# LayerNorm mean sum on GpSimd: split of the conv tile loads into an early and a late group, with the accumulation reordered to match

A Trainium2 kernel in raw Bass, reviewed for correctness before it was run.

## The reference

~~~python
import math
import jax, jax.numpy as jnp
from jax import lax
import numpy as np
D_MODEL = 1024
BATCH = 1
SEQ = 1024
DEPTH = 1
D_SSM = D_MODEL
SSM_GROUP = 16
N_SSM_GROUPS = D_SSM // SSM_GROUP
SSM_STATE = 64
DT_MIN = 1e-3
DT_MAX = 1e-1
D_CONV = D_MODEL
CONV_WIDTH = 31
D_FF = ((8 * D_MODEL // 3 + 127) // 128) * 128
FFN_RESIDUAL_SCALE = 0.5
D_IN_PROJ = D_SSM + 2 * D_CONV + 2 * D_MODEL
RMS_EPS = 1e-6
LN_EPS = 1e-5
kernel_name = "macaron_s5_conformer_gated_hybrid"
def rms_norm(x, g):
    xf = x.astype(jnp.float32)
    y = xf * lax.rsqrt(jnp.mean(xf * xf, axis=-1, keepdims=True) + RMS_EPS)
    return (y * g.astype(jnp.float32)).astype(x.dtype)
def layer_norm(x, g, b):
    xf = x.astype(jnp.float32)
    mu = jnp.mean(xf, axis=-1, keepdims=True)
    xc = xf - mu
    var = jnp.mean(xc * xc, axis=-1, keepdims=True)
    y = xc * lax.rsqrt(var + LN_EPS) * g.astype(jnp.float32) + b.astype(jnp.float32)
    return y.astype(x.dtype)
def swiglu_ffn(h, w_up, w_down):
    gate, up = jnp.split(h @ w_up, 2, axis=-1)
    return (jax.nn.silu(gate) * up) @ w_down
def _ssm_combine(left, right):
    a1r, a1i, b1r, b1i = left
    a2r, a2i, b2r, b2i = right
    ar = a2r * a1r - a2i * a1i
    ai = a2r * a1i + a2i * a1r
    br = a2r * b1r - a2i * b1i + b2r
    bi = a2r * b1i + a2i * b1r + b2i
    return (ar, ai, br, bi)
def s5_ssm(u, a_re, a_im, log_dt, b_re, b_im, c_re, c_im, d_skip):
    f32 = jnp.float32
    bsz, seq, _ = u.shape
    ug = u.astype(f32).reshape(bsz, seq, N_SSM_GROUPS, SSM_GROUP)
    dt = jnp.exp(log_dt.astype(f32))[:, None]
    ar = a_re.astype(f32)
    ai = a_im.astype(f32)
    mag = jnp.exp(dt * ar)
    abar_re = mag * jnp.cos(dt * ai)
    abar_im = mag * jnp.sin(dt * ai)
    den = ar * ar + ai * ai
    nr = abar_re - 1.0
    ni = abar_im
    f_re = (nr * ar + ni * ai) / den
    f_im = (ni * ar - nr * ai) / den
    br_ = b_re.astype(f32)
    bi_ = b_im.astype(f32)
    bb_re = f_re[..., None] * br_ - f_im[..., None] * bi_
    bb_im = f_re[..., None] * bi_ + f_im[..., None] * br_
    bu_re = jnp.einsum('blgi,gpi->blgp', ug, bb_re)
    bu_im = jnp.einsum('blgi,gpi->blgp', ug, bb_im)
    a_seq_re = jnp.broadcast_to(abar_re[None, None], (1, seq, N_SSM_GROUPS, SSM_STATE))
    a_seq_im = jnp.broadcast_to(abar_im[None, None], (1, seq, N_SSM_GROUPS, SSM_STATE))
    _, _, s_re, s_im = lax.associative_scan(
        _ssm_combine, (a_seq_re, a_seq_im, bu_re, bu_im), axis=1)
    y = (jnp.einsum('blgp,gop->blgo', s_re, c_re.astype(f32))
         - jnp.einsum('blgp,gop->blgo', s_im, c_im.astype(f32)))
    y = y.reshape(bsz, seq, D_SSM) + d_skip.astype(f32) * u.astype(f32)
    return y.astype(u.dtype)
def conformer_conv(v, w_dw, b_dw, ln_g, ln_b, w_pw):
    val, gate = jnp.split(v, 2, axis=-1)
    z = val * jax.nn.sigmoid(gate)
    z = lax.conv_general_dilated(
        z, w_dw, window_strides=(1,), padding=[(CONV_WIDTH - 1, 0)],
        dimension_numbers=('NWC', 'WIO', 'NWC'),
        feature_group_count=D_CONV) + b_dw
    z = jax.nn.silu(layer_norm(z, ln_g, ln_b))
    return z @ w_pw
def setup_inputs(seed: int = 0) -> dict:
    key = jax.random.key(seed)
    ks = jax.random.split(key, 25)
    f32 = jnp.float32
    def nrm(k, shape, scale):
        return jax.random.normal(k, shape, f32) * scale
    def gain(k, shape):
        return 1.0 + 0.02 * jax.random.normal(k, shape, f32)
    n_idx = jnp.arange(SSM_STATE, dtype=f32)
    a_re = -0.5 + 0.01 * jax.random.normal(ks[6], (DEPTH, N_SSM_GROUPS, SSM_STATE), f32)
    a_im = math.pi * n_idx + 0.01 * jax.random.normal(ks[7], (DEPTH, N_SSM_GROUPS, SSM_STATE), f32)
    log_dt = jax.random.uniform(ks[8], (DEPTH, N_SSM_GROUPS), f32,
                                minval=math.log(DT_MIN), maxval=math.log(DT_MAX))
    cplx = math.sqrt(0.5)
    return {
        "x": jax.random.normal(ks[0], (BATCH, SEQ, D_MODEL), f32),
        "norm_ffn1_g": gain(ks[1], (DEPTH, D_MODEL)),
        "w_ffn1_up": nrm(ks[2], (DEPTH, D_MODEL, 2 * D_FF), D_MODEL ** -0.5),
        "w_ffn1_down": nrm(ks[3], (DEPTH, D_FF, D_MODEL), D_FF ** -0.5),
        "norm_mix_g": gain(ks[4], (DEPTH, D_MODEL)),
        "w_in": nrm(ks[5], (DEPTH, D_MODEL, D_IN_PROJ), D_MODEL ** -0.5),
        "ssm_a_re": a_re,
        "ssm_a_im": a_im,
        "ssm_log_dt": log_dt,
        "ssm_b_re": nrm(ks[9], (DEPTH, N_SSM_GROUPS, SSM_STATE, SSM_GROUP), cplx * SSM_GROUP ** -0.5),
        "ssm_b_im": nrm(ks[10], (DEPTH, N_SSM_GROUPS, SSM_STATE, SSM_GROUP), cplx * SSM_GROUP ** -0.5),
        "ssm_c_re": nrm(ks[11], (DEPTH, N_SSM_GROUPS, SSM_GROUP, SSM_STATE), cplx * SSM_STATE ** -0.5),
        "ssm_c_im": nrm(ks[12], (DEPTH, N_SSM_GROUPS, SSM_GROUP, SSM_STATE), cplx * SSM_STATE ** -0.5),
        "ssm_d": nrm(ks[13], (DEPTH, D_SSM), 1.0),
        "w_ssm_glu": nrm(ks[14], (DEPTH, D_SSM, 2 * D_MODEL), D_SSM ** -0.5),
        "conv_dw_w": nrm(ks[15], (DEPTH, CONV_WIDTH, 1, D_CONV), CONV_WIDTH ** -0.5),
        "conv_dw_b": nrm(ks[16], (DEPTH, D_CONV), 0.02),
        "conv_ln_g": gain(ks[17], (DEPTH, D_CONV)),
        "conv_ln_b": nrm(ks[18], (DEPTH, D_CONV), 0.02),
        "w_conv_pw": nrm(ks[19], (DEPTH, D_CONV, D_MODEL), D_CONV ** -0.5),
        "w_out": nrm(ks[20], (DEPTH, D_MODEL, D_MODEL), D_MODEL ** -0.5),
        "norm_ffn2_g": gain(ks[21], (DEPTH, D_MODEL)),
        "w_ffn2_up": nrm(ks[22], (DEPTH, D_MODEL, 2 * D_FF), D_MODEL ** -0.5),
        "w_ffn2_down": nrm(ks[23], (DEPTH, D_FF, D_MODEL), D_FF ** -0.5),
        "norm_final_g": gain(ks[24], (D_MODEL,)),
    }
def reference(x, norm_ffn1_g, w_ffn1_up, w_ffn1_down, norm_mix_g, w_in,
              ssm_a_re, ssm_a_im, ssm_log_dt, ssm_b_re, ssm_b_im, ssm_c_re, ssm_c_im,
              ssm_d, w_ssm_glu, conv_dw_w, conv_dw_b, conv_ln_g, conv_ln_b, w_conv_pw,
              w_out, norm_ffn2_g, w_ffn2_up, w_ffn2_down, norm_final_g):
    for l in range(DEPTH):
        h = rms_norm(x, norm_ffn1_g[l])
        x = x + FFN_RESIDUAL_SCALE * swiglu_ffn(h, w_ffn1_up[l], w_ffn1_down[l])
        h = rms_norm(x, norm_mix_g[l])
        proj = h @ w_in[l]
        u_ssm, v_conv, gate_logits = jnp.split(proj, [D_SSM, D_SSM + 2 * D_CONV], axis=-1)
        y_ssm = s5_ssm(u_ssm, ssm_a_re[l], ssm_a_im[l], ssm_log_dt[l], ssm_b_re[l],
                       ssm_b_im[l], ssm_c_re[l], ssm_c_im[l], ssm_d[l])
        glu_val, glu_gate = jnp.split(jax.nn.gelu(y_ssm) @ w_ssm_glu[l], 2, axis=-1)
        y_a = glu_val * jax.nn.sigmoid(glu_gate)
        y_b = conformer_conv(v_conv, conv_dw_w[l], conv_dw_b[l], conv_ln_g[l],
                             conv_ln_b[l], w_conv_pw[l])
        g_a, g_b = jnp.split(jax.nn.sigmoid(gate_logits), 2, axis=-1)
        x = x + (g_a * y_a + g_b * y_b) @ w_out[l]
        h = rms_norm(x, norm_ffn2_g[l])
        x = x + FFN_RESIDUAL_SCALE * swiglu_ffn(h, w_ffn2_up[l], w_ffn2_down[l])
    return rms_norm(x, norm_final_g)
_drawn_inputs = setup_inputs
def setup_inputs(seed=0):
    import zlib
    import numpy as np
    out = dict(_drawn_inputs(seed))
    spreads = {}
    factors = {'norm_ffn1_g': 6.062,
     'norm_mix_g': 27.988,
     'ssm_a_re': 64.0,
     'ssm_a_im': 42.112,
     'ssm_log_dt': 42.36,
     'ssm_b_re': 59.08,
     'ssm_b_im': 58.672,
     'ssm_c_re': 59.312,
     'ssm_c_im': 58.888,
     'conv_dw_b': 35.108,
     'conv_ln_g': 191.244,
     'conv_ln_b': 193.179,
     'norm_ffn2_g': 30.176,
     'norm_final_g': 23.205}
    for name, (base, spread) in spreads.items():
        noise = np.random.default_rng([zlib.crc32(name.encode()), seed]).standard_normal(out[name].shape)
        drawn = base * np.exp(spread * noise) if base else spread * noise
        out[name] = __import__('jax').numpy.asarray(drawn.astype(out[name].dtype))
    for name, factor in factors.items():
        out[name] = (out[name] * factor).astype(out[name].dtype)
    return out
~~~

## The kernel before

This version passed the check below.

Parts that the change does not touch are left out, as marked.

~~~python
from contextlib import ExitStack
import math
import numpy as np
import concourse.bass as bass
from concourse import mybir
from concourse.alu_op_type import AluOpType as ALU
F32 = mybir.dt.float32
F32R = mybir.dt.float32r
I32 = mybir.dt.int32
ACT = mybir.ActivationFunctionType
P = 128
D = 1024
L = 1024
KT = D // P
DFF = ((8 * D // 3 + 127) // 128) * 128
FT = DFF // P
FI = FT // 2
HW = 512
J = 8
C = L // J
SG = 16
NS = 64
NG = D // SG
GQ = P // SG
PR = GQ // 2
NP = NG // 2
TAPS = 31
PAD = 4
ZB = 2 * J - 1
RMS_EPS = 1e-6
LN_EPS = 1e-5
GELU_A = 0.044715
GELU_S = 2.0 * math.sqrt(2.0 / math.pi)
RINT = 12582912.0
RSQRT_SEED = 1597463007.0
T_BAR, T_BAI = 0, PR * J * SG
T_CAR = 2 * PR * J * SG
T_CAI = T_CAR + PR * (J + 1) * SG
T_COS = T_CAI + PR * (J + 1) * SG
T_SIN = T_COS + PR * C
T_M8 = T_SIN + PR * C
T_ALL = T_M8 + PR
# ... lines 43 to 59 left out
def build(nc, x, norm_ffn1_g, w_ffn1_up, w_ffn1_down, norm_mix_g, w_in, ssm_a_re, ssm_a_im, ssm_log_dt,
# ... lines 61 to 63 left out
    def sb(name, shape, dt=F32):
        return ctx.enter_context(nc.sbuf_tensor(name, shape, dt))
    def sem(name):
        return ctx.enter_context(nc.semaphore(name))
    def sems(name, n):
        return [sem(f"{name}{i}") for i in range(n)]
    def scratch(name, shape):
        return nc.dram_tensor(name, shape, F32).ap()
# ... lines 72 to 75 left out
    d_gelu = scratch("d_gelu", [KT, P, L])
    d_conv = scratch("d_conv", [KT, P, L])
    d_ga = scratch("d_ga", [KT, P, L])
    d_gb = scratch("d_gb", [KT, P, L])
    d_ma = scratch("d_ma", [KT, P, L])
    XT = sb("XT", [P, KT, L])
# ... lines 82 to 91 left out
    G = [sb(f"G{h}", [P, HW]) for h in range(2)]
    TAB = sb("TAB", [P, T_ALL])
    RT = sb("RT", [P, 2, PR, P])
    S = sb("S", [P, 2, PR, C + 1])
    TMP = sb("TMP", [P, 3, HW])
# ... lines 97 to 103 left out
    dq = sb("dq", [SG, GQ])
    xf = XT[:, :, :].rearrange("p k n -> p (k n)")
    Z = xf[:, 0:ZB * (PAD + C)].rearrange("p (b c) -> p b c", b=ZB)
    o = ZB * (PAD + C)
    CV, UY, UGf, YC, MTf, KKf = [xf[:, o + i * L:o + (i + 1) * L] for i in range(6)]
    UG = UGf.rearrange("p (g c) -> p g c", g=GQ)
    MT = MTf.rearrange("p (g n) -> p g n", g=GQ)
    KK = KKf.rearrange("p (g n) -> p g n", g=GQ)
    nrm = TAB[:, 0:6 * HW].rearrange("p (a n) -> p a n", a=6)
    SQ, RS, NV, NT = [nrm[:, 0, :], nrm[:, 1, :]], [nrm[:, 2, :], nrm[:, 3, :]], nrm[:, 4, :], nrm[:, 5, :]
    NRM_ROOM = {"nmx": (RS, NV, NT)}
# ... lines 115 to 122 left out
    CT = sf[:, 0:2 * NP * SG].rearrange("p (a r i) -> p a r i", a=2, i=SG)
    Cnat = [rt, sf[:, 0:L]]
    PW = tf[:, 0:2 * NP * (J + 1)].rearrange("p (a t r) -> p a t r", a=2, t=J + 1)
    E0 = 2 * NP * (J + 1)
    EE = tf[:, E0:E0 + 14 * NP].rearrange("p (a e r) -> p a e r", a=2, e=7)
# ... lines 128 to 142 left out
    BA = TAB[:, T_BAR:T_CAR].rearrange("p (a r n) -> p a r n", a=2, n=J * SG)
    CA = TAB[:, T_CAR:T_COS].rearrange("p (a r n) -> p a r n", a=2, n=(J + 1) * SG)
    COS, SIN = TAB[:, T_COS:T_SIN], TAB[:, T_SIN:T_M8]
    M8q = TAB[:, T_M8:T_ALL]
    NRM_ROOM["nf2"] = ([tf[:, 0:HW], tf[:, HW:L]], tf[:, L:L + HW], rt[:, 0:HW])
    GN = [G[0][:, :], G[1][:, :], rt[:, HW:L]]
    GAB = tf[:, 0:L]
    glb = [b[:, h * HW:(h + 1) * HW] for b in (TAB, KKf, rt) for h in range(2)]
    NB = len(glb)
    GBB = [TAB[:, L:2 * L], TAB[:, 2 * L:3 * L]]
    MAB = [rt, tf[:, 0:L]]
    SQ4 = [nrm[:, i, :] for i in range(4)]
    LS = [rt[:, 0:HW], rt[:, HW:L]]
# ... lines 156 to 158 left out
    GF = tf[:, 0:D]
    dwn = TAB[0:TAPS, 0:D]
    PU = [[ctx.enter_context(nc.psum_tensor(f"PU{h}{s}", [P, HW], F32)) for s in range(2)] for h in range(2)]
    PD = [ctx.enter_context(nc.psum_tensor(f"PD{b}", [P, HW], F32)) for b in range(4)]
    PUf = [PU[0][0], PU[0][1], PU[1][0], PU[1][1]]
    R_MIX = FT
    R_GLU = R_MIX + 2 * KT
    R_PW = R_GLU + KT
    R_OUT = R_PW + KT // 2
    R_FFN2 = R_OUT + KT // 2
    R_END = R_FFN2 + FT
    U_MIX, U_FFN2 = FT, FT + KT
    w_raw, w_hi, w_lo = sem("w_raw"), sem("w_hi"), sem("w_lo")
    d_raw, d_hi, d_lo = sem("d_raw"), sem("d_hi"), sem("d_lo")
    gu_full, gu_free = sems("gu_full", 2), sems("gu_free", 2)
    g_ready = sems("g_ready", 2)
    const = sem("const")
    passed = sem("passed")
    x_ld, x_full, x_evac = sems("x_ld", J), sem("x_full"), sems("x_evac", 2)
    x_sq, x_chain, x_diag = sem("x_sq"), sem("x_chain"), sem("x_diag")
    n_full, n_g, n_hi, n_lo = sem("n_full"), sem("n_g"), sem("n_hi"), sem("n_lo")
    gain_ld, gain_tr = sem("gain_ld"), sem("gain_tr")
    row_ld, row_bc, row_tr, par_in, vec_in = sem("row_ld"), sem("row_bc"), sem("row_tr"), sem("par_in"), sem("vec_in")
    c_ld, c_tr, c_in, b_ld = sem("c_ld"), sem("c_tr"), sem("c_in"), sem("b_ld")
    dw_ld, dw_tr, dw_in = sem("dw_ld"), sem("dw_tr"), sem("dw_in")
    par_chain, par_done = sem("par_chain"), sem("par_done")
    tab_chain, tab_saved = sem("tab_chain"), sem("tab_saved")
    norms = {n: {k: sem(f"{n}_{k}") for k in ("sq", "acc", "used", "chain", "hn", "hi", "lo")}
             for n in ("nmx", "nf2")}
    a_hi, a_lo = sems("a_hi", 2), sems("a_lo", 2)
    dn_full, dn_free = sem("dn_full"), sems("dn_free", 4)
    m = {k: sem("m_" + k) for k in (
        "x_saved ba_ld ca_ld rot_ld z_rep conv cv_saved u_full0 u_full1 u_sb u_saved ug_ld rt_tr rt k_full k_sb k_d "
        "mt_ld delta rot chain y_full y_sb y_saved yc_ld gel gelu gelu_sig gelu_saved ga_w g_saved0 g_saved1 "
        "wq mt_zero s_zero gchain dd").split()}
    l = {k: sem("l_" + k) for k in (
        "ld macc vacc sum_in mean cen chain sq var sig ln_sig aff").split()}
    b_ = {k: sem("b_" + k) for k in (
        "gl_hi gl_lo ga_ld t p_hi p_lo gb_ld m m2 m_hi m_lo xo_ld x fin_ld fin_tr fin_sb fin_sq fin_chain fin_out").split()}
    gl_ld, ma_saved, out_saved = sems("gl_ld", NB), sems("ma_saved", 2), sem("out_saved")
    block = ctx.enter_context(nc.Block())
    cols = lambda w: w[0].rearrange("(k p) n -> p k n", p=P)
    x_rows = x[0].rearrange("(c j) d -> j c d", j=J)
    out_rows = out[0].rearrange("(c j) d -> j c d", j=J)
    hs = [slice(0, HW), slice(HW, L)]
    f32 = lambda ap: ap.bitcast(F32)
    ORDER = {n: [(k, h) for h in range(2) for k in range(KT)] for n in ("nmx",)}
    ORDER["nf2"] = [(2 * p_ + a, h) for p_ in range(KT // 2) for h in range(2) for a in range(2)]
    FIN = [(b // 2, b % 2) for b in range(J)] + [(J // 2 + b % 4, b // 4) for b in range(J)]
    def added(name, n):
        return sum(k > 0 for k, h in ORDER[name][:n])
    def wait(eng, sem_, value):
        if not isinstance(value, int) or value > 0:
            eng.wait_ge(sem_, value)
    def alone(eng):
        eng.sem_inc(passed, 1)
    @block.sync
    def _(sp):
        for j in range(6):
            sp.dma_start(xs[j], x_rows[j]).then_inc(x_ld[j], 16)
        def load_pair(src, col0, col1, raw_free):
            if raw_free is not None:
                sp.wait_ge(w_lo, raw_free)
            sp.dma_start(Wraw[:, 0], src[:, :, bass.ds(col0, P)]).then_inc(w_raw, 16)
            sp.dma_start(Wraw[:, 1], src[:, :, bass.ds(col1, P)]).then_inc(w_raw, 16)
        def load_unit(dst, src, raw_free):
            if raw_free is not None:
                sp.wait_ge(d_lo, raw_free)
                alone(sp)
            sp.dma_start(dst, src).then_inc(d_raw, 16)
# ... lines 229 to 259 left out
        for h in range(2):
            sp.dma_start(d_x[:, :, hs[h]].rearrange("k p n -> p k n"), XT[:, :, hs[h]]).then_inc(m["x_saved"], 16)
        sp.wait_ge(tab_saved, 16 * KT)
        sp.wait_ge(norms["nmx"]["lo"], 2 * KT)
        sp.dma_start(TAB[:, 0:T_CAR], d_tab[0, :, 0:T_CAR]).then_inc(m["ba_ld"], 16)
        def y_roundtrip(q):
# ... lines 266 to 271 left out
            alone(sp)
            wait(sp, m["gelu_saved"], q * 16)
            alone(sp)
            sp.dma_start(YC, d_y).then_inc(m["yc_ld"], 16)
# ... lines 276 to 339 left out
                y_roundtrip(q)
        def conv_store(q):
            sp.wait_ge(m["conv"], q * TAPS + TAPS)
            sp.dma_start(tile_of(d_conv, q), CV).then_inc(m["cv_saved"], 16)
        def gelu_load(n):
            k, h = n % (KT - 1), n // (KT - 1)
            if n >= NB:
                sp.wait_ge(b_["gl_lo"], n - NB + 1)
            if k == KT - 2:
                sp.wait_ge(m["gelu_saved"], 16 * (KT - 1))
            sp.dma_start(glb[n % NB], d_gelu[k, :, hs[h]]).then_inc(gl_ld[n % NB], 16)
        mix_loads(0, True, False)
        with sp.Fori(1, KT - 1) as q:
            mix_loads(q, False, False)
        mix_loads(KT - 1, False, True)
        sp.wait_ge(b_["gl_lo"], 2 * KT)
        for h in range(2):
            sp.wait_ge(m[f"g_saved{h}"], 32 * KT)
        def glu_io(p, behind=lambda: None):
            wait(sp, b_["t"], p * 2)
            sp.dma_start(GAB, tile_of(d_ga, p)).then_inc(b_["ga_ld"], 16)
            for h in range(2):
                sp.wait_ge(b_["t"], p * 2 + (h + 1))
                sp.dma_start(tile_of(d_ma, p)[:, hs[h]], G[h][:, :]).then_inc(ma_saved[h], 16)
            behind()
        def conv_loads():
            conv_store(KT - 1)
            sp.wait_ge(m["cv_saved"], 16 * KT)
            for k in (0, 1, 2, 3, 7):
                sp.dma_start(XT[:, k, :], d_conv[k]).then_inc(l["ld"], 16)
        glu_pair(2, R_GLU + 2)
        sp.wait_ge(m["cv_saved"], 16 * (KT - 1))
        for k in (4, 5, 6):
            sp.dma_start(XT[:, k, :], d_conv[k]).then_inc(l["ld"], 16)
        glu_io(0, conv_loads)
        with sp.Fori(1, KT - 2) as p:
            glu_pair(p + 2, p + (R_GLU + 2))
            glu_io(p)
        pw, wo = cols(w_conv_pw), cols(w_out)
        for n in range(2):
            load_pair(pw, 2 * n * P, (2 * n + 1) * P, R_PW + n)
            glu_io(KT - 2 + n)
        for h in range(2):
            sp.wait_ge(ma_saved[h], 16 * KT)
        def pw_io(n):
            if n:
                sp.wait_ge(b_["m"], 4 * n)
            for a in range(2):
                sp.dma_start(GBB[a], d_gb[2 * n + a]).then_inc(b_["gb_ld"], 16)
                sp.dma_start(MAB[a], d_ma[2 * n + a]).then_inc(b_["gb_ld"], 16)
        sp.wait_ge(l["sig"], 2 * KT)
        for n in range(KT // 2):
            pw_io(n)
            if n < 2:
                load_pair(pw, 2 * (n + 2) * P, (2 * (n + 2) + 1) * P, R_PW + n + 2)
            else:
                load_pair(wo, 2 * (n - 2) * P, (2 * (n - 2) + 1) * P, R_OUT + n - 2)
        up2, down2 = cols(w_ffn2_up), w_ffn2_down[0]
        for n in range(KT // 2):
            if n == 0:
                sp.wait_ge(b_["m"], 4 * (KT // 2))
            else:
                sp.wait_ge(gu_free[1], R_OUT + n)
            for a in range(2):
                sp.dma_start(GBB[a], d_x[2 * n + a]).then_inc(b_["xo_ld"], 16)
            if n < 2:
                load_pair(wo, 2 * (n + 2) * P, (2 * (n + 2) + 1) * P, R_OUT + n + 2)
# ... lines 407 to 422 left out
    def _(pool):
        g = nc.gpsimd
        g.memset(ones[:, :], 1.0 / D).then_inc(const, 1)
        g.memset(ident[:, :], 0.0).then_inc(const, 1)
        pool.wait_ge(const, 2)
        g.affine_select(out=ident[:, :], in_=ident[:, :], compare_op=ALU.not_equal, fill=1.0, base=0,
                        pattern=[[-1, P]], channel_multiplier=1).then_inc(const, 1)
        n = 0
        def step(ins):
            nonlocal n
            ins.then_inc(tab_chain, 1)
            n += 1
            pool.wait_ge(tab_chain, n)
        def cmul(out_re, out_im, ar, ai, br, bi, t1, t2, do):
            do(g.tensor_tensor(t1, ar, br, ALU.mult))
# ... lines 438 to 448 left out
        for dst, src in small:
            pool.dma_start(dst, src).then_inc(row_ld, 16)
        for b in range(2 * J):
            j, ks = b // 2, slice(4 * (b % 2), 4 * (b % 2) + 4)
            at = slice(j * P, (j + 1) * P)
            pool.wait_ge(n_hi, b + 1)
            g.tensor_tensor(Hlo[:, ks, at], G[b % 2][:, :].rearrange("p (k c) -> p k c", c=P), f32(Hhi[:, ks, at]),
                            ALU.subtract).then_inc(n_lo, 1)
        pool.wait_ge(n_full, 2 * J)
        pool.wait_ge(x_sq, J)
        pool.dma_start(dwn, conv_dw_w[0][:, 0, :]).then_inc(dw_ld, 16)
        for a, c in enumerate((ssm_c_re, ssm_c_im)):
            nat = Cnat[a].rearrange("p (t n) -> p t n", t=KT)
            for z in range(2):
                pool.dma_start(nat[:, :, z * NS:(z + 1) * NS], c[0].rearrange("(t g) o p -> (g o) t p", t=KT))\
                    .then_inc(c_ld, 16)
        pool.wait_ge(c_tr, 4)
        for a, b in enumerate((ssm_b_re, ssm_b_im)):
            pool.dma_start(Bb[:, a], b[0].rearrange("(r a) p i -> (a p) r i", a=2)).then_inc(b_ld, 16)
        pool.wait_ge(par_done, 1)
        pool.wait_ge(b_ld, 32)
        pool.wait_ge(c_in, 8)
        fr = frfi[:, 0, :].unsqueeze(2).to_broadcast([P, NP, SG])
        fi = frfi[:, 1, :].unsqueeze(2).to_broadcast([P, NP, SG])
# ... lines 473 to 480 left out
        PER = 4 + 1 + 6 + 7 + 2 + 6 * 7
        def tile_table(q):
            n = 0
            def qstep(ins):
                nonlocal n
                ins.then_inc(tab_chain, 1)
                n += 1
                pool.wait_ge(tab_chain, q * PER + (base + n))
                if n in (17, 18, 19):
                    alone(pool)
            r4 = slice(q * PR, (q + 1) * PR) if isinstance(q, int) else bass.ds(q * PR, PR)
            qstep(g.tensor_copy(pwq, PW[:, :, :, r4]))
            qstep(g.tensor_copy(eeq, EE[:, :, :, r4]))
            qstep(g.tensor_copy(bbq, Bb[:, :, r4, :]))
            qstep(g.tensor_copy(ctq, CT[:, :, r4, :]))
            wait(pool, tab_saved, q * 16)
            qstep(g.tensor_copy(M8q, M8[:, r4]))
            pw_ = [[pwq[:, a, 0:nt, :].rearrange("p t r -> p r t").unsqueeze(3).to_broadcast([P, PR, nt, SG])
# ... lines 499 to 524 left out
            for e in range(7):
                w = 2 ** e
                c1, s1 = [eeq[:, a, e, :].unsqueeze(2).to_broadcast([P, PR, w]) for a in range(2)]
                t1 = Bsc[:, 0:PR * w].rearrange("p (r c) -> p r c", c=w)
                c0, s0 = co[:, :, 0:w], si[:, :, 0:w]
                c2, s2 = co[:, :, w:2 * w], si[:, :, w:2 * w]
                qstep(g.tensor_tensor(c2, c0, c1, ALU.mult))
                qstep(g.tensor_tensor(t1, s0, s1, ALU.mult))
                qstep(g.tensor_tensor(c2, c2, t1, ALU.subtract))
                qstep(g.tensor_tensor(s2, s0, c1, ALU.mult))
                qstep(g.tensor_tensor(t1, c0, s1, ALU.mult))
                qstep(g.tensor_tensor(s2, s2, t1, ALU.add))
            assert n == PER, n
            pool.dma_start(d_tab[bass.ds(q, 1)].rearrange("a p n -> (a p) n"), TAB[:, :]).then_inc(tab_saved, 16)
        tile_table(0)
        with pool.Fori(1, KT) as q:
            tile_table(q)
        pool.wait_ge(tab_saved, 16 * KT)
        def add_squares(name):
            for n, (k, h) in enumerate(ORDER[name]):
                if k:
                    pool.wait_ge(norms[name]["sq"], n + 1)
                    wait(pool, norms[name]["acc"], added(name, n))
                    acc = NRM_ROOM[name][0][h]
                    g.tensor_tensor(acc, acc, SQ[added(name, n) % 2], ALU.add).then_inc(norms[name]["acc"], 1)
        def lo(name):
            for n in range(2 * KT):
                at = Hlo[:, n % KT, hs[n // KT]]
                pool.wait_ge(norms[name]["hi"], n + 1)
                g.tensor_tensor(at, GN[n % 3], f32(Hhi[:, n % KT, hs[n // KT]]), ALU.subtract)\
                    .then_inc(norms[name]["lo"], 1)
        add_squares("nmx")
        lo("nmx")
        pool.wait_ge(l["ld"], 16 * KT)
        for n in range(2 * (KT - 1)):
            k, h = n % (KT - 1) + 1, n // (KT - 1)
            wait(pool, l["macc"], n)
            g.tensor_tensor(LS[h], XT[:, 0, hs[h]] if k == 1 else LS[h], XT[:, k, hs[h]], ALU.add).then_inc(l["macc"], 1)
        for n in range(2 * KT):
            if n % KT:
                pool.wait_ge(l["sq"], n + 1)
                wait(pool, l["vacc"], n - 1 - n // KT)
                g.tensor_tensor(LS[n // KT], LS[n // KT], SQ4[n % 4], ALU.add).then_inc(l["vacc"], 1)
        add_squares("nf2")
        lo("nf2")
        pool.wait_ge(norms["nf2"]["hn"], 2 * KT)
        pool.dma_start(GF, norm_final_g.partition_broadcast(P)).then_inc(b_["fin_ld"], 16)
    @block.tensor
    def _(pe):
        mm, tr = nc.tensor.matmul, nc.tensor.transpose
        pe.wait_ge(const, 3)
        def x_raw(j):
            pe.wait_ge(x_ld[j], 16)
            for kh in range(2):
                b = 2 * j + kh
                if b >= 4:
                    pe.wait_ge(x_evac[kh], j - 1)
                for k in range(4):
                    last = tr(PD[b % 4][:, k * P:(k + 1) * P], xs[j][:, (4 * kh + k) * P:(4 * kh + k + 1) * P],
                              ident[:, :])
                last.then_inc(x_full, 1)
        def x_normed(j):
            pe.wait_ge(x_diag, j + 1)
            for kh in range(2):
                b = 2 * j + kh
                bank = b % 4 if j < 4 else 2 + kh
                if b == 3:
                    pe.wait_ge(vec_in, 1)
                if b >= 4:
                    pe.wait_ge(n_g, b - 3 if j < 4 else b - 1)
                for k in range(4):
# ... lines 596 to 627 left out
        def fin_block(b):
# ... lines 629 to 631 left out
            for k in range(4):
                last = tr(PUf[b % 4][:, k * P:(k + 1) * P], XT[:, 4 * kh + k, j * P:(j + 1) * P], ident[:, :])
            last.then_inc(b_["fin_tr"], 1)
        def pair_half(r, s, h, ready, behind={}):
            pair_waits(r, h)
            pair_tiles(r, s, h, ready, range(KT), behind)
        def pair_waits(r, h):
            if h == 0:
                pe.wait_ge(w_lo, r + 1)
            wait(pe, gu_free[h], r)
        def pair_tiles(r, s, h, ready, ks, behind={}):
            for k in ks:
                pe.wait_ge(*ready(k, h))
                for side in range(2):
# ... lines 646 to 653 left out
        def ffn(n, r0, u0, ready, after):
            def body(i, last=False):
# ... lines 656 to 664 left out
                for h in range(2):
                    pe.wait_ge(a_lo[h], i * 2 + 2)
                    for d in range(KT):
                        b = (8 * h + d) % 4
                        wait(pe, dn_free[b], i * 4 + (8 * h + d) // 4)
                        for s in range(2):
                            w = slice(d * P, (d + 1) * P)
# ... lines 672 to 733 left out
        def mix(q, first, end=False):
# ... lines 735 to 739 left out
            if first:
                for b in range(4):
                    pe.wait_ge(dn_free[b], 4 * FI)
            wait(pe, m["k_sb"], q * 2)
            for h in range(2):
                for k in range(KT):
# ... lines 746 to 748 left out
                    last = mm(PD[h][:, :], Dlo[:, 0, w], Hhi[:, k, hs[h]], start=False, stop=k == KT - 1)
                last.then_inc(m[f"u_full{h}"], 1)
            pe.wait_ge(m["ba_ld"], q * 16 + 16)
            wait(pe, m["y_sb"], q * 2)
            for a in range(2):
                for pr in range(PR):
                    last = tr(PD[2 + a][:, pr * P:(pr + 1) * P], BA[:, a, pr, :], ident[:, :])
                last.then_inc(m["rt_tr"], 1)
            if end:
                kernel_of_chunk(q)
            pair_half(q * 2 + (R_MIX + 1), 1, 0, mix_ready)
            if not end:
                kernel_of_chunk(q)
            pe.wait_ge(m["ug_ld"], q * (16 * J) + 16 * J)
            pe.wait_ge(m["rt"], q * 2 + 2)
            for g in range(GQ):
                at = slice(NS * (g % 2), NS * (g % 2) + NS)
                for a in range(2):
                    last = mm(PD[2 + a][at, (g // 2) * P:(g // 2 + 1) * P], RT[:, a, g // 2, at], UG[:, g, :],
                              start=True, stop=True)
            last.then_inc(m["delta"], 1)
            pair_half(q * 2 + (R_MIX + 1), 1, 1, mix_ready)
        mix(0, True)
        with pe.Fori(1, KT - 1) as q:
            mix(q, False)
        mix(KT - 1, False, True)
        glu_ready = lambda k, h: (b_["gl_lo"], (KT - 1) * h + k + 1 if k < KT - 1 else 2 * (KT - 1) + 1 + h)
        def glu(i, behind=({},) * 4):
            for s in range(2):
                for h in range(2):
                    pair_half(i * 2 + (R_GLU + s), s, h, glu_ready, behind[2 * s + h])
        def ln_mean():
            for h in range(2):
                pe.wait_ge(l["macc"], (KT - 1) * (h + 1))
                mm(PD[h][:, :], ones[:, :], LS[h], start=True, stop=True).then_inc(l["mean"], 1)
        def ln_var(h):
            pe.wait_ge(l["vacc"], (KT - 1) * (h + 1))
            mm(PD[2 + h][:, :], ones[:, :], LS[h], start=True, stop=True).then_inc(l["var"], 1)
        pair_waits(R_GLU, 0)
        pair_tiles(R_GLU, 0, 0, glu_ready, range(KT - 1))
        s5_outputs(KT - 1)
        pair_waits(R_GLU, 1)
        pair_tiles(R_GLU, 0, 1, glu_ready, range(KT - 1))
        for h in range(2):
            pair_tiles(R_GLU, 0, h, glu_ready, [KT - 1])
        for h in range(2):
            pair_half(R_GLU + 1, 1, h, glu_ready)
        glu(1, ({}, {6: ln_mean}, {}, {}))
        glu(2, ({2: lambda: ln_var(0)}, {4: lambda: ln_var(1)}, {}, {}))
        glu(3)
        for r0, lo in ((R_PW, b_["p_lo"]), (R_OUT, b_["m_lo"])):
            for n in range(KT // 2):
                for h in range(2):
                    end = r0 == R_OUT and (n, h) == (KT // 2 - 1, 1)
                    pair_half(r0 + n, n % 2, h, lambda k, h: (lo, KT * h + k + 1),
                              {3: lambda: norm_sum("nf2", 0)} if end else {})
        norm_sum("nf2", 1)
        ffn(1, R_FFN2, U_FFN2, lambda k, h: (norms["nf2"]["lo"], KT * h + k + 1), None)
        fin_block(J - 1)
        for b in range(J, 2 * J):
            for bank in range(4) if b in (J, J + 4) else ():
                pe.wait_ge(dn_free[bank], 8 * FI - (b == J))
            fin_block(b)
    @block.scalar
    def _(act):
        fn = nc.scalar.activation
        act.dma_start(rows[0:KT, 0:P], norm_ffn1_g[0].rearrange("(k p) -> k p", p=P)).then_inc(gain_ld, 16)
# ... lines 816 to 820 left out
        def x_step(j):
            if j < J:
                act.wait_ge(x_full, 2 * j + 1)
                fn(XT[:, 0:4, j * P:(j + 1) * P], PD[2 * j % 4][:, :].rearrange("p (k c) -> p k c", c=P), ACT.Copy)\
                    .then_inc(x_evac[0], 1)
            if j == 0:
# ... lines 827 to 848 left out
        def split_pair(r, s, wait_used=True):
# ... lines 850 to 852 left out
            fn(Whi[s][:, :, :, :], Wraw[:, :, :, :], ACT.Copy).then_inc(w_hi, 1)
        def split_unit(u, s, used, value):
            act.wait_ge(d_raw, u * 16 + 16)
            wait(act, used, value)
            fn(Dhi[:, s, :], Draw[:, :], ACT.Copy).then_inc(d_hi, 1)
        def square(name, n, k, h, ready):
            act.wait_ge(*ready)
            j = added(name, n)
            if j >= 2:
                act.wait_ge(norms[name]["acc"], j - 1)
            fn(SQ[j % 2] if k else NRM_ROOM[name][0][h], XT[:, k, hs[h]], ACT.Square).then_inc(norms[name]["sq"], 1)
        def norm(name, xt_ready, split=True):
            nm = norms[name]
            if xt_ready:
                for n in range(2 * KT):
                    square(name, n, n % KT, n // KT, xt_ready(n % KT, n // KT))
            if split:
                for n in range(2 * KT):
                    act.wait_ge(nm["hn"], n + 1)
                    fn(Hhi[:, n % KT, hs[n // KT]], GN[n % 3], ACT.Copy).then_inc(nm["hi"], 1)
        def ffn(n, r0, u0):
            act.wait_ge(norms["nf2"]["lo"] if n else n_lo, 2 * KT)
            def body(i, last):
                for s in range(2):
                    for h in range(2):
                        act.wait_ge(gu_full[h], i * 2 + (r0 - n * 2 * FI + s + 1))
                        wait(act, a_lo[h], i * 2 + s)
                        fn(G[h][:, :], PU[h][0][:, :], ACT.Silu).then_inc(g_ready[h], 1)
                        if s == 0:
# ... lines 882 to 916 left out
        def kernel_of_chunk(q):
            act.wait_ge(m["k_full"], q + 1)
            wait(act, m["mt_ld"], q * (16 * J))
            for g2 in range(2):
                fn(KK[0:SG].rearrange("i (r a) n -> i a r n", a=2)[:, g2],
                   PD[g2][0:SG, :].rearrange("i (r n) -> i r n", n=P), ACT.Copy).then_inc(m["k_sb"], 1)
        def mix(q, first, last=False):
# ... lines 924 to 926 left out
            for h in range(2):
                act.wait_ge(gu_full[h], r + 1)
                wait(act, m[f"g_saved{h}"], q * 32)
                fn(G[h][:, :], PU[h][1][:, :], ACT.Sigmoid).then_inc(g_ready[h], 1)
                if h == 0:
# ... lines 932 to 945 left out
            for h in range(2):
                act.wait_ge(m[f"u_full{h}"], q + 1)
                wait(act, m["y_saved"], q * (16 * J))
                if first:
                    act.wait_ge(m["x_saved"], 32)
# ... lines 951 to 995 left out
        def glu(i, behind=lambda s, h: None):
            for s in range(2):
                for h in range(2):
                    act.wait_ge(gu_full[h], i * 2 + (R_GLU + s + 1))
                    wait(act, ma_saved[h], i * 32 + s * 16)
                    fn(G[h][:, :], PU[h][1][:, :], ACT.Sigmoid).then_inc(g_ready[h], 1)
                    if h == 1:
                        split_pair(i * 2 + (R_GLU + s + 2), s)
                    behind(s, h)
        def ln_squares(c):
            for n in range(4 * c, 4 * c + 4):
                act.wait_ge(l["cen"], n + 1)
                if n % KT:
                    wait(act, l["vacc"], n - 4 - (n - 4) // KT if n >= 5 else 0)
                    act.wait_ge(b_["gl_lo"], 2 * KT)
                    dst = SQ4[n % 4]
                else:
                    act.wait_ge(l["mean"], 2)
                    dst = LS[n // KT]
                fn(dst, XT[:, n % KT, hs[n // KT]], ACT.Square).then_inc(l["sq"], 1)
        def ln_sigmoid(c):
            for n in range(4 * c, 4 * c + 4):
                k, h = n % KT, n // KT
                act.wait_ge(l["sum_in"], n + 1)
                if n >= 2:
                    act.wait_ge(l["sig"], n - 1)
                fn(SQ[n % 2], XT[:, k, hs[h]], ACT.Sigmoid, scale=vecs[:, 5 * KT + k:5 * KT + k + 1],
                   bias=vecs[:, 6 * KT + k:6 * KT + k + 1]).then_inc(l["ln_sig"], 1)
        def hi_half(h, free, ready, hi):
            act.wait_ge(gu_full[h], free)
            for k in range(KT):
                act.wait_ge(*ready(k, h))
                fn(Hhi[:, k, hs[h]], XT[:, k, hs[h]], ACT.Copy).then_inc(hi, 1)
        p_hi = lambda h: hi_half(h, R_PW, lambda k, h: (l["sig"], KT * h + k + 1), b_["p_hi"])
        m_hi = lambda h: hi_half(h, R_OUT, lambda k, h: (b_["m"], 4 * (k // 2) + 2 * h + k % 2 + 1), b_["m_hi"])
        glu(0)
# ... lines 1032 to 1070 left out
    def _(dve):
# ... lines 1072 to 1194 left out
        def rsqrt(dst, src, eps, chain, room=(NV, NT), between={}):
            i = 0
            def step(ins):
                nonlocal i
                chain.up(ins)
                if i in between:
                    between[i]()
                i += 1
                dve.wait_ge(chain.sem, chain.n)
            NV, NT = room
            step(ts(NV, src, eps, None, ALU.add))
            step(ts(dst.bitcast(I32), NV.bitcast(I32), -0.5, RSQRT_SEED, ALU.mult, ALU.add))
            for _ in range(3):
                step(stt(NT, dst, -0.5, dst, ALU.mult, ALU.mult))
                step(tt(NT, NT, NV, ALU.mult))
                step(stt(dst, NT, 1.5, dst, ALU.add, ALU.mult))
        chains = {n: Count(norms[n]["chain"]) for n in norms}
        def norm_rsqrt(name, h, between={}):
            dve.wait_ge(norms[name]["used"], h + 1)
            bank = PD[h] if name == "nf2" else PU[h][0]
            rsqrt(NRM_ROOM[name][0][h], bank[:, :], RMS_EPS, chains[name], NRM_ROOM[name][1:], between)
        def scale(name, gain, n, dst):
            k, h = n % KT, n // KT
            stt(dst, XT[:, k, hs[h]], vecs[:, gain * KT + k:gain * KT + k + 1], NRM_ROOM[name][0][h], ALU.mult, ALU.mult)\
                .then_inc(norms[name]["hn"], 1)
        def norm(name, gain):
# ... lines 1221 to 1230 left out
        def ffn(n, r0, u0, g0, after):
            def body(i, last, end=False):
                fill = par_steps.get(i, {}) if isinstance(i, int) else {}
                for s in range(2):
                    for h in range(2):
                        dve.wait_ge(g_ready[h], i * 2 + (g0 - n * 2 * FI + s + 1))
                        tt(G[h][:, :], G[h][:, :], PU[h][1][:, :], ALU.mult).then_inc(gu_free[h], 1)
                        dve.wait_ge(gu_free[h], i * 2 + (r0 - n * 2 * FI + s + 1))
                        wait(dve, dn_full, i * 16)
                        v.tensor_copy(Ahi[:, s, hs[h]], G[h][:, :]).then_inc(a_hi[h], 1)
                        dve.wait_ge(a_hi[h], i * 2 + (s + 1))
# ... lines 1242 to 1248 left out
                def add(h, d):
                    z = 8 * h + d
                    dve.wait_ge(dn_full, i * 16 + (z + 1))
                    stt(XT[:, d, hs[h]], PD[z % 4][:, :], 0.5, XT[:, d, hs[h]], ALU.mult, ALU.add)\
                        .then_inc(dn_free[z % 4], 1)
                for h in range(2):
# ... lines 1255 to 1265 left out
        def x_step(j):
# ... lines 1267 to 1283 left out
            if j < J:
                dve.wait_ge(x_full, 2 * j + 2)
                v.tensor_copy(XT[:, 4:8, j * P:(j + 1) * P], PD[(2 * j + 1) % 4][:, :].rearrange("p (k c) -> p k c", c=P))\
                    .then_inc(x_evac[1], 1)
        rows_chain = Count(x_chain)
# ... lines 1289 to 1315 left out
        ROT = 5 + 1 + 2 * PR + 6
        def taps(q, s0, s1):
            for s in range(s0, s1):
                z_ = Z[:, J - 1 - s % J:ZB - s % J, PAD - s // J:PAD - s // J + C]
                w_ = wq[:, TAPS - 1 - s:TAPS - s]
                if s == 0:
                    dve.wait_ge(m["z_rep"], q + 1)
                    dve.wait_ge(m["wq"], q * 3 + 3)
                    wait(dve, m["cv_saved"], q * 16)
                    ts(CVb, z_, w_, wq[:, TAPS:TAPS + 1], ALU.mult, ALU.add).then_inc(m["conv"], 1)
                else:
# ... lines 1327 to 1349 left out
        def mix(q, first, last=False):
            r = q * 2 + R_MIX
            wait(dve, m["conv"], q * TAPS)
            wait(dve, m["dd"], q)
            v.tensor_copy(wq[:, 0:TAPS], wdw[:, bass.ds(q, 1), :].rearrange("p a t -> p (a t)")).then_inc(m["wq"], 1)
            v.tensor_copy(wq[:, TAPS:TAPS + 1], vecs[:, bass.ds(q + 4 * KT, 1)]).then_inc(m["wq"], 1)
# ... lines 1356 to 1375 left out
            def step(ins):
                nonlocal n
                ins.then_inc(m["chain"], 1)
                n += 1
                dve.wait_ge(m["chain"], q * ROT + n)
            dve.wait_ge(m["delta"], q + 1)
            dve.wait_ge(m["rot_ld"], q * 16 + 16)
# ... lines 1383 to 1439 left out
        def ln_center(c):
            for n in range(4 * c, 4 * c + 4):
                dve.wait_ge(l["mean"], n // KT + 1)
                xt = XT[:, n % KT, hs[n // KT]]
                tt(xt, xt, PD[n // KT][:, :], ALU.subtract).then_inc(l["cen"], 1)
        chain = Count(l["chain"])
        def ln_scale(c):
            for n in range(4 * c, 4 * c + 4):
                xt = XT[:, n % KT, hs[n // KT]]
                tt(xt, xt, RS[n // KT], ALU.mult).then_inc(l["sum_in"], 1)
                if n % 4:
                    ln_end(n - 1)
            ln_end(4 * c + 3)
        def ln_end(n):
            k, h = n % KT, n // KT
            xt = XT[:, k, hs[h]]
            dve.wait_ge(l["ln_sig"], n + 1)
            ts(xt, xt, vecs[:, 5 * KT + k:5 * KT + k + 1], vecs[:, 6 * KT + k:6 * KT + k + 1], ALU.mult, ALU.add)\
                .then_inc(l["aff"], 1)
            dve.wait_ge(l["aff"], n + 1)
            tt(xt, xt, SQ[n % 2], ALU.mult).then_inc(l["sig"], 1)
        def lo_half(h, hi, lo):
            for k in range(KT):
                dve.wait_ge(hi, KT * h + k + 1)
                tt(Hlo[:, k, hs[h]], XT[:, k, hs[h]], f32(Hhi[:, k, hs[h]]), ALU.subtract).then_inc(lo, 1)
        def behind_1(c):
            if c:
                ln_center(c - 1)
        def behind_2(c):
            if c == 0:
                ln_center(3)
            if c in (1, 2):
                dve.wait_ge(l["var"], c)
                dve.wait_ge(l["vacc"], 2 * (KT - 1))
                rsqrt(RS[c - 1], PD[1 + c][:, :], LN_EPS, chain)
            if c == 3:
                ln_scale(0)
# ... lines 1477 to 1488 left out
        for n in range(KT // 2):
            dve.wait_ge(b_["gb_ld"], 64 * (n + 1))
            for h in range(2):
                dve.wait_ge(gu_full[h], R_PW + n + 1)
                for a in range(2):
                    tt(XT[:, 2 * n + a, hs[h]], GBB[a][:, hs[h]], PU[h][a][:, :], ALU.mult)\
                        .then_inc(b_["m2"] if a == 0 else gu_free[h], 1)
                dve.wait_ge(b_["m2"], 2 * n + h + 1)
# ... lines 1497 to 1535 left out
_INS = ["x", "norm_ffn1_g", "w_ffn1_up", "w_ffn1_down", "norm_mix_g", "w_in", "ssm_a_re", "ssm_a_im", "ssm_log_dt",
        "ssm_b_re", "ssm_b_im", "ssm_c_re", "ssm_c_im", "ssm_d", "w_ssm_glu", "conv_dw_w", "conv_dw_b", "conv_ln_g",
        "conv_ln_b", "w_conv_pw", "w_out", "norm_ffn2_g", "w_ffn2_up", "w_ffn2_down", "norm_final_g"]
def kernel(**inputs):
# ... lines 1540 to 1545 left out
    for name in _INS:
        a = _np.ascontiguousarray(inputs[name])
        arrays[f"in_{name}"] = a
        args.append(nc.dram_tensor(f"in_{name}", a.shape, _mybir.dt.from_np(a.dtype), kind="ExternalInput").ap())
    out = nc.dram_tensor("out", (1, L, D), F32, kind="ExternalOutput").ap()
# ... lines 1551 to 1554 left out
~~~

## The change

The mean of the conformer LayerNorm is a sum of eight conv tiles that GpSimd accumulates into `LS[0]` and `LS[1]`. Tiles 4, 5 and 6 are already reloaded before the other five, but the sum used to wait for all eight. The change gives the three early loads their own semaphore, `ld_early`, so GpSimd can add 4+5+6 for both halves while the first GLU pair runs. It then finishes with tiles 0, 1, 2, 3 and 7 when `ld` arrives, and TensorE's mean matmuls wait on the new counts.

~~~diff
--- before.py
+++ after.py
@@ -191,9 +191,9 @@
         "x_saved ba_ld ca_ld rot_ld z_rep conv cv_saved u_full0 u_full1 u_sb u_saved ug_ld rt_tr rt k_full k_sb k_d "
         "mt_ld delta rot chain y_full y_sb y_saved yc_ld gel gelu gelu_sig gelu_saved ga_w g_saved0 g_saved1 "
         "wq mt_zero s_zero gchain dd").split()}
     l = {k: sem("l_" + k) for k in (
-        "ld macc vacc sum_in mean cen chain sq var sig ln_sig aff").split()}
+        "ld_early ld macc vacc sum_in mean cen chain sq var sig ln_sig aff").split()}
     b_ = {k: sem("b_" + k) for k in (
         "gl_hi gl_lo ga_ld t p_hi p_lo gb_ld m m2 m_hi m_lo xo_ld x fin_ld fin_tr fin_sb fin_sq fin_chain fin_out").split()}
     gl_ld, ma_saved, out_saved = sems("gl_ld", NB), sems("ma_saved", 2), sem("out_saved")
     block = ctx.enter_context(nc.Block())
@@ -369,9 +369,9 @@
                 sp.dma_start(XT[:, k, :], d_conv[k]).then_inc(l["ld"], 16)
         glu_pair(2, R_GLU + 2)
         sp.wait_ge(m["cv_saved"], 16 * (KT - 1))
         for k in (4, 5, 6):
-            sp.dma_start(XT[:, k, :], d_conv[k]).then_inc(l["ld"], 16)
+            sp.dma_start(XT[:, k, :], d_conv[k]).then_inc(l["ld_early"], 16)
         glu_io(0, conv_loads)
         with sp.Fori(1, KT - 2) as p:
             glu_pair(p + 2, p + (R_GLU + 2))
             glu_io(p)
@@ -554,13 +554,17 @@
                 g.tensor_tensor(at, GN[n % 3], f32(Hhi[:, n % KT, hs[n // KT]]), ALU.subtract)\
                     .then_inc(norms[name]["lo"], 1)
         add_squares("nmx")
         lo("nmx")
-        pool.wait_ge(l["ld"], 16 * KT)
-        for n in range(2 * (KT - 1)):
-            k, h = n % (KT - 1) + 1, n // (KT - 1)
-            wait(pool, l["macc"], n)
-            g.tensor_tensor(LS[h], XT[:, 0, hs[h]] if k == 1 else LS[h], XT[:, k, hs[h]], ALU.add).then_inc(l["macc"], 1)
+        n = 0
+        for ks, sem_, value in (((5, 6), l["ld_early"], 16 * 3), ((0, 1, 2, 3, 7), l["ld"], 16 * (KT - 3))):
+            pool.wait_ge(sem_, value)
+            for h in range(2):
+                for k in ks:
+                    wait(pool, l["macc"], n)
+                    g.tensor_tensor(LS[h], XT[:, 4, hs[h]] if k == 5 else LS[h], XT[:, k, hs[h]], ALU.add)\
+                        .then_inc(l["macc"], 1)
+                    n += 1
         for n in range(2 * KT):
             if n % KT:
                 pool.wait_ge(l["sq"], n + 1)
                 wait(pool, l["vacc"], n - 1 - n // KT)
@@ -778,9 +782,9 @@
                 for h in range(2):
                     pair_half(i * 2 + (R_GLU + s), s, h, glu_ready, behind[2 * s + h])
         def ln_mean():
             for h in range(2):
-                pe.wait_ge(l["macc"], (KT - 1) * (h + 1))
+                pe.wait_ge(l["macc"], (9, 14)[h])
                 mm(PD[h][:, :], ones[:, :], LS[h], start=True, stop=True).then_inc(l["mean"], 1)
         def ln_var(h):
             pe.wait_ge(l["vacc"], (KT - 1) * (h + 1))
             mm(PD[2 + h][:, :], ones[:, :], LS[h], start=True, stop=True).then_inc(l["var"], 1)
~~~

## The check

The check is the build for the chip, then a run in the instruction-level simulator with its race detector on. The run must end, and the outputs must be finite and agree with the reference within bounds. The ways it can end:

A. it passes
B. a data race: two accesses to the same memory (SBUF, PSUM or DRAM) that nothing orders, a PSUM bank conflict among them
C. a semaphore race: a wait that different increments can meet, or an increment or clear that is not ordered with a wait and can change what the wait sees
D. deadlock or hang: instructions wait on each other for ever, whether the build finds the cycle, the simulator stops, or the run times out
E. NaN or inf turns up in an output or on the way
F. wrong values: finite, but they differ from the reference by more than the check allows
G. a read of memory that was never written or still holds another tile's data, or an access out of bounds
H. the build refuses the kernel: no space, an operand or instruction that the hardware rules do not allow, or a check of the builder such as low-precision accumulation
I. the chip stops the program with an error

## The review, before the run

**`LS` written earlier than before (least trusted place).** `LS = [rt[:, 0:HW], rt[:, HW:L]]` shares bytes with `glb[4]` and `glb[5]`, the landing slots of the gelu loads, and with `RT`. Before, the first write to `LS` came after `ld >= 128`, so after `glu_io(0)` and its waits on `b_["t"]`. Now it comes after `ld_early >= 48`.

The early DMAs are issued by SP after `sp.wait_ge(b_["gl_lo"], 2 * KT)`. `glu_ready` numbers `gl_lo` as 1..14 for the loaded tiles and 15, 16 for the last chunk, so 16 means every gelu tile has been split. `gelu_load` itself frees a slot on `gl_lo`, so that count does mark the last read of `glb`.

The order is therefore split → SP → DMA → GpSimd. The delta matmuls that read `RT` come before the gelu loads into the same bytes.

The window that lost its cover runs from `gl_lo = 16` to `ld = 128`. It holds GLU matmuls, sigmoids into `G`, the last conv taps (`Z`, `wq`, `CV`) and the `GAB` load into `tf`. None of the shown code there touches `rt`. `MAB[0]` and the nf2 scratch come after `l["sig"]`.

**XT regions.** `Z` ends at 1980, `CV` at 3004, `UY` at 4028, `UG` at 5052, `YC` at 6076, `MT` at 7100 and `KK` at 8124. Tiles 4..6 cover 4096..7168, so the last chunk's taps, still running in `Z` and `CV`, do not overlap them. These loads stand where they stood; only their semaphore changed. Nothing in the shown code writes these tiles between the load and the Pool read.

**DMA counts.** Early: three DMAs × 16 = 48, waited as `16 * 3`. Late: `(0, 1, 2, 3, 7)` is five × 16 = 80, waited as `16 * (KT - 3)`. Both waits ask for the full total of their semaphore. The Trainium skill's page "DMA: Bandwidth & Descriptors" warns that increments of several DMAs in flight can fill a partial count; two separate semaphores avoid exactly that. `ld` no longer reaches 128, so any leftover wait for 128 would hang. The only wait in the shown code is the replaced one, and centring, squares and sigmoid go by `mean`, `cen` and `sum_in`.

**`macc` counts.** h=0 k=5,6 gives 1, 2; h=1 gives 3, 4; late h=0 gives 5..9; late h=1 gives 10..14. `LS[0]` is complete at 9 and `LS[1]` at 14, matching `(9, 14)[h]`. Keeping 7 for h=0 would have read a partial sum. `wait(pool, l["macc"], n)` makes each add wait for the one before, so the GpSimd read-after-write chain holds, and n runs on across both groups.

**Sum contents.** The start is `XT[:, 4] + XT[:, 5]` at `k == 5`, then 6, 0, 1, 2, 3, 7: eight tiles, each once. The first operation of each half reads no old `LS`, so there is no uninitialised read. Only fp32 rounding order differs.

**Downstream.** `ln_center` on half 0 starts at `mean >= 1`, after `macc` 9, when every half-0 read is finished. Remaining Pool reads are in half 1's columns. ScalarE overwrites `LS` with a square only at `mean >= 2`, and the `vacc` adds wait on `sq`. `PD[0]` and `PD[1]` are still written after the late loads, so they keep their earlier ordering.

**Deadlock.** The late loads still need only GLU pair 0 and the last conv. PE blocks on `macc` in `glu(1)`, as before. The early adds hold nothing that SP needs to issue the early or the late loads.

**Build.** Semaphores go from about 150 to 151 by the shown lines; the skill's overview gives 256 per core. The Pool-level `n` is reset after `step` is last used, and `tile_table` and the helpers keep their own. Engine, dtype and operand shapes match the old adds, and none is in PSUM.

Chances: A 91%, B 3%, C 1%, D 2%, E 0.5%, F 1%, G 0.5%, H 0.8%, I 0.2%.

Forecast: A

## The result

The version passed the check.

## Which parts matter

Each of these was run through the same check:

- the change without its part at lines 373 to 373 (from `sp.dma_start(XT[:, k, :], d_conv[k]).then_inc(l["ld"], 16)`) of the kernel before: deadlocked ("DeadlockException: Deadlock detected! / simulate(): machine quiescent with 30 timeline(s) still parked — deadlock: /   core 0 I-1221: parked on SemWait { wait: SyncWait { sync_type: semaphore, id: 210, ant_name: Some("l_ld_early"), wait_mode: sem_ge_imm, wait_value: Some(48), wait_reg: None }, receive_overhead_ns: 35 }")
- the change without its part at lines 558 to 562 (from `pool.wait_ge(l["ld"], 16 * KT)`) of the kernel before: deadlocked ("DeadlockException: Deadlock detected! / simulate(): machine quiescent with 38 timeline(s) still parked — deadlock: /   core 0 I-1221: parked on SemWait { wait: SyncWait { sync_type: semaphore, id: 211, ant_name: Some("l_ld"), wait_mode: sem_ge_imm, wait_value: Some(128), wait_reg: None }, receive_overhead_ns: 35 }")
- the change without its part at lines 782 to 782 (from `pe.wait_ge(l["macc"], (KT - 1) * (h + 1))`) of the kernel before: failed with a data race ("RaceCondition: Single-core race (core 0) / READ(RT) without proper synchronization with prior op WRITE(RT) which is Pool instruction #590, but this READ is only synchronized with Pool instructions through #588. / Prior Instruction I-1238 :  PL TensorTensor wait:S[l_macc]>=8 out=[dt.float32@RT_set:[[1024, 128], [1, 512]]] in=[dt.float32@RT_set:[[1024, 128], [1, 512]], dt.float32@XT_set+7168:[[8192, 128], [1, 512]]] op=AluOpType.add  update:S[l_macc]++1")

## Why

The version passed the build, the race-detecting simulation and the comparison. Besides the declaration of `ld_early`, three places carry the change, and a run with each left out shows it is needed.

**Early loads and their semaphore.** On SP, the loop over tiles 4, 5 and 6 comes after `sp.wait_ge(m["cv_saved"], 16 * (KT - 1))` and now increments `l["ld_early"]`. Three DMAs give 48. On Pool, `lo("nmx")` is followed by the wait for `16 * 3`, then by the early adds.

With the old increment kept, those three DMAs raise `ld` and nothing in the kernel raises `ld_early`. Pool then stands at a wait that has no producer. The run ended as `l_ld_early` parked with `wait_value: Some(48)`.

**Late loads and the Pool loop.** `conv_loads` issues tiles 0, 1, 2, 3 and 7 on `ld`, five DMAs or 80. The new Pool wait is `16 * (KT - 3)`, also 80.

With the old Pool block kept, Pool waits for 128 after `lo("nmx")`. SP's only remaining increments of `ld` are those five, so the count stops at 80. SP does not need Pool in order to issue them; the missing 48 went to the other semaphore. The run shows `l_ld` parked with `wait_value: Some(128)`.

**The count that frees the mean matmul.** The order of adds is now early half 0 (1, 2), early half 1 (3, 4), late half 0 (5 to 9), late half 1 (10 to 14). So `LS[0]` is complete at 9 and `LS[1]` at 14, which is `(9, 14)[h]`.

The old formula gives 7 and 14. At 7, half 0 still lacks its last two adds, so TensorE could read `LS[0]` while Pool is still adding to it. The run without this part reported a race on `RT`, where `LS` lives.

The unordered write waits for `l_macc` >= 8 and reads `XT` at element 7168, which is tile 7 of half 0. It is the ninth add, the last of the two (eighth and ninth) that 9 covers and 7 does not. The second half's 14 is the same in both formulas.

**Chain and contents.** `wait(pool, l["macc"], n)` with one running `n` across both groups keeps each add behind the one before. The first add of each half is `k == 5` and reads `XT[:, 4]` instead of `LS`, so no old bytes enter, and each tile is added once. Leaving the test at `k == 1` would read `LS` before it is seeded, and the restart of the sum at tile 1 would drop three tiles, 5 and 6 among them; not run.

**Earlier writes into `rt`.** `LS` shares bytes with two slots of `glb`. The early loads are issued after `sp.wait_ge(b_["gl_lo"], 2 * KT)` in SP's code, so Pool's wait on them inherits that the gelu tiles have been split out of those slots. Issuing the early loads before that wait would remove this cover; not run.

**Reuse afterwards.** The square that overwrites `LS` sits behind `act.wait_ge(l["mean"], 2)`, so both mean matmuls have read it first.

**Not settled.** No run isolates the `rt` aliasing window; it rests on the full pass and on the lines quoted. The step that raises `gl_lo` is among the omitted lines, and its meaning is inferred from `gelu_load`. No timing is shown, so whether the split saves time is open.

## On a chip

The pass leaves open how closely the reordered fp32 sum agrees with the reference on a chip; nothing shown measures that. The order between these loads and the adds does not depend on DMAs finishing in issue order, because each wait asks for the whole total of its own semaphore (48 and 80), which the Trainium skill's page "DMA: Bandwidth & Descriptors" says is the only value that means all data has landed. No chip run is shown.

## The review in hindsight

The forecast was right, and the deciding step was the enumeration of `macc`: "h=0 k=5,6 gives 1, 2; h=1 gives 3, 4; late h=0 gives 5..9". That pinned 9 as the first safe value for half 0, and the warning about keeping 7 matches the run that raced on `RT` at the ninth add.

The statement that a leftover wait for 128 would hang was also borne out by the run that kept the old Pool block.

The review put its least trust in the early write to `LS` and closed it through SP's `gl_lo` wait. No left-out run tests that place, so the full pass is its only confirmation. The review's semaphore total, "about 150 to 151", counts the shown lines, and a recount of them gives 151; the build accepted the kernel.

## What to carry to other kernels

When one semaphore's DMAs are split over two, recount each new total and change every wait on the old one: here either half of the split alone deadlocked. When a producer's loop order changes, recompute the value at which each partial result is complete, even if the number of steps is unchanged; the old count of 7 became a race because half 0 now finishes at 9. When work is started earlier, look for what else lives in the destination bytes and find the wait that the new, earlier start still inherits.
